# A change to a kernel

A Trainium2 kernel in raw Bass. Each change is traced through the code before it is run; then its result is given, and at the end why.

## The inputs

From the reference program:

~~~python
D_MODEL = 2048
BATCH = 1
SEQ = 512
DEPTH = 1
CHUNK = 64
Q_BLOCK = 128
SB_HEADS = 8
SB_HEAD_DIM = 128
SB_WIDTH = SB_HEADS * SB_HEAD_DIM
SA_HEADS = 8
SA_HEAD_DIM = 128
SA_WIDTH = SA_HEADS * SA_HEAD_DIM
IDX_HEADS = 16
IDX_DIM = 64
TOPK_MAX = 256
RMS_EPS = 1e-6
IN_WIDTH = 4 * SB_WIDTH + 4 * SA_WIDTH + IDX_HEADS * IDX_DIM + IDX_DIM + IDX_HEADS + 2 * D_MODEL
kernel_name = "hybrid_stickbreak_dsa_gated_block"
_drawn_inputs = setup_inputs
def setup_inputs(seed: int = 0) -> dict:
    key = jax.random.key(seed)
    ks = jax.random.split(key, 7)
    x = jax.random.normal(ks[0], (BATCH, SEQ, D_MODEL), jnp.float32)
    norm_gain = 1.0 + 0.01 * jax.random.normal(ks[1], (DEPTH, D_MODEL), jnp.float32)
    w_in = jax.random.normal(ks[2], (DEPTH, D_MODEL, IN_WIDTH), jnp.float32) * D_MODEL ** -0.5
    w_branch_sb = jax.random.normal(ks[3], (DEPTH, SB_WIDTH, D_MODEL), jnp.float32) * SB_WIDTH ** -0.5
    w_branch_sa = jax.random.normal(ks[4], (DEPTH, SA_WIDTH, D_MODEL), jnp.float32) * SA_WIDTH ** -0.5
    w_out = jax.random.normal(ks[5], (DEPTH, D_MODEL, D_MODEL), jnp.float32) * D_MODEL ** -0.5
    final_norm_gain = 1.0 + 0.01 * jax.random.normal(ks[6], (D_MODEL,), jnp.float32)
    return {"x": x, "norm_gain": norm_gain, "w_in": w_in, "w_branch_sb": w_branch_sb,
            "w_branch_sa": w_branch_sa, "w_out": w_out, "final_norm_gain": final_norm_gain}
def setup_inputs(seed=0):
    import zlib
    import numpy as np
    out = dict(_drawn_inputs(seed))
    spreads = {}
    factors = {'norm_gain': 3.462, 'final_norm_gain': 5.574}
    for name, (base, spread) in spreads.items():
        noise = np.random.default_rng([zlib.crc32(name.encode()), seed]).standard_normal(out[name].shape)
        drawn = base * np.exp(spread * noise) if base else spread * noise
        out[name] = __import__('jax').numpy.asarray(drawn.astype(out[name].dtype))
    for name, factor in factors.items():
        out[name] = (out[name] * factor).astype(out[name].dtype)
    return out
~~~

## The kernel

This version passes the check below. Parts that the changes do not touch are left out, as marked.

~~~python
from contextlib import ExitStack
import concourse.bass as bass
from concourse import mybir
D_MODEL, SEQ = 2048, 512
HEADS, HD = 8, 128
IDX_HEADS, IDX_DIM = 16, 64
TOPK = min(256, SEQ // 4)
EPS = 1e-6
P = 128
QT = SEQ // P
KT = D_MODEL // P
CW = 512
NS = KT // 2
RING = 4
LEAD = 2
BIG = 1e30
HIDDEN, TAKEN = -3.0e38, -3.4e38
COL_SB = 0
COL_QIX = 8 * HEADS * HD
COL_KIX = COL_QIX + IDX_HEADS * IDX_DIM
KW = IDX_DIM + IDX_HEADS
COL_GATE = COL_KIX + KW
C_QIX, C_SB, C_SA, C_GATE, C_BRANCH, C_OUT, C_END = 0, 2, 10, 18, 26, 30, 34
WK = [SEQ - P * i for i in range(QT)]
OK = [sum(WK[:i]) for i in range(QT)]
WQ = [P * (i + 1) for i in range(QT)]
OQ = [sum(WQ[:i]) for i in range(QT)]
TRI = sum(WK)
SMALL = 1024
def build(nc, x, norm_gain, w_in, w_branch_sb, w_branch_sa, w_out, final_gain, out):
    F, R, I = mybir.dt.float32, mybir.dt.float32r, mybir.dt.int32
    ALU, ACT, AX = mybir.AluOpType, mybir.ActivationFunctionType, mybir.AxisListType
    ds = bass.ds
    place = {}
    def at(name, shape, dt, offset):
        return nc.alloc_sbuf_tensor_at(name, [P] + shape, dt, offset=offset)
    top = [(nc.sbuf_base + 31) // 32 * 32]
    def region(name, size):
        place[name] = top[0]
        top[0] += size
        return place[name]
    TILE = 4 * SEQ
# ... lines 43 to 53 left out
    u_hi = at("u_hi", [KT, SEQ], R, place["u_hi"])
    u_lo = at("u_lo", [KT, SEQ], R, place["u_lo"])
    hres = at("hres", [QT, D_MODEL], F, place["u_hi"])
    area = at("area", [32, SEQ], F, place["area"])
    area_r = at("area_r", [32, SEQ], R, place["area"])
    xs = at("xs", [QT, D_MODEL], F, place["area"])
    half = place["area"] + 16 * TILE
    ixw = at("ixw", [KT, KW], F, half)
    ixw_hi = at("ixw_hi", [KT, KW], R, half + 4 * KT * KW)
    ixw_lo = at("ixw_lo", [KT, KW], R, half + 8 * KT * KW)
    stage = at("stage", [2, 2, CW], F, place["stage"])
    w_hi = at("w_hi", [RING, 2, CW], R, place["w_hi"])
# ... lines 66 to 72 left out
    full = at("full", [2, SEQ], F, w2)
    eb = at("eb", [2, SEQ], F, w2 + 2 * TILE)
    v_t = at("v_t", [SEQ], F, w2 + 3 * TILE)
    og = at("og", [SEQ], F, w2 + 4 * TILE)
    gain = at("gain", [D_MODEL], F, work)
    junk = at("junk", [D_MODEL], F, work + 4 * TILE)
    kix_hi = at("kix_hi", [SEQ], R, work)
    kix_lo = at("kix_lo", [SEQ], R, work + TILE)
    kw_t = at("kw_t", [SEQ], F, work + 2 * TILE)
    relu = at("relu", [2, SEQ], F, work + 8 * TILE)
    score = at("score", [2, SEQ], F, work + 10 * TILE)
    dist_i = at("dist_i", [TRI], I, work + 3 * TILE)
    o_in = at("o_in", [HEADS, SEQ], F, work)
# ... lines 86 to 90 left out
    ident = at("ident", [P], F, place["const"])
# ... lines 92 to 94 left out
    before = at("before", [P], F, place["const"] + 16 * P)
# ... lines 96 to 106 left out
    ss, var, root, rinv, tmp, rstd = [small(n, [QT]) for n in ("ss", "var", "root", "rinv", "tmp", "rstd")]
# ... lines 108 to 110 left out
    proj = [nc.alloc_psum_tensor(f"proj{i}", [P, CW], F) for i in range(4)]
    attn = [nc.alloc_psum_tensor(f"attn{i}", [P, CW], F) for i in range(4)]
    o_dram = nc.dram_tensor("o_scratch", (2 * HEADS, P, SEQ), F, kind="Internal").ap()
# ... lines 114 to 119 left out
    def sem(name):
        return nc.alloc_semaphore(name)
    strip_loaded = [sem("strip_loaded0"), sem("strip_loaded1")]
    strip_hi, strip_lo, strip_used = sem("strip_hi"), sem("strip_lo"), sem("strip_used")
    proj_done, proj_free = sem("proj_done"), sem("proj_free")
    x_loaded = [sem(f"x_loaded{i}") for i in range(QT)]
    gain_loaded, ixw_loaded, consts, masks = sem("gain_loaded"), sem("ixw_loaded"), sem("consts"), sem("masks")
    sumsq, norm_step, rooted, xn_ready = sem("sumsq"), sem("norm_step"), sem("rooted"), sem("xn_ready")
    xt_done, u_hi_ready, u_lo_ready = sem("xt_done"), sem("u_hi_ready"), sem("u_lo_ready")
    ixw_hi_ready, ixw_lo_ready, kw_done, kw_copied = sem("ixw_hi_ready"), sem("ixw_lo_ready"), sem("kw_done"), sem("kw_copied")
    kix_hi_ready, kix_lo_ready, kix_both = sem("kix_hi_ready"), sem("kix_lo_ready"), sem("kix_both")
    wix_turned, wix_ready, dist_ready, far_ready = sem("wix_turned"), sem("wix_ready"), sem("dist_ready"), sem("far_ready")
    qix_hi_ready = sem("qix_hi_ready")
    dots_done, relu_ready, relu_used, pick_step = sem("dots_done"), sem("relu_ready"), sem("relu_used"), sem("pick_step")
    v_staged, qk_hi, qk_lo = sem("v_staged"), sem("qk_hi"), sem("qk_lo")
    v_turned, v_hi, v_lo = sem("v_turned"), sem("v_hi"), sem("v_lo")
    z_done, e_step, e_ready, sp_step, sp_ready = sem("z_done"), sem("e_step"), sem("e_ready"), sem("sp_step"), sem("sp_ready")
    sp_hi, sp_lo, c_done = sem("sp_hi"), sem("sp_lo"), sem("c_done")
    w_full, w_low, av_done = sem("w_full"), sem("w_low"), sem("av_done")
    gate_exp, silu_step, o_ready, o_stored = sem("gate_exp"), sem("silu_step"), sem("o_ready"), sem("o_stored")
    lg_ready, max_ready, p_exp, inv_ready, p_ready = sem("lg_ready"), sem("max_ready"), sem("p_exp"), sem("inv_ready"), sem("p_ready")
    pt_done, pt_hi = sem("pt_done"), sem("pt_hi")
    sig_step = sem("sig_step")
    o_loaded = [sem(f"o_loaded{i}") for i in range(4)]
    o_hi, o_lo = sem("o_hi"), sem("o_lo")
    branch_sa_done, attn_free, mix_step, mix_ready, mix_hi, mix_lo = (
        sem("branch_sa_done"), sem("attn_free"), sem("mix_step"), sem("mix_ready"), sem("mix_hi"), sem("mix_lo"))
    res_loaded, fgain_loaded, h_ready, sq_done, y_stored = (
        sem("res_loaded"), sem("fgain_loaded"), sem("h_ready"), sem("sq_done"), sem("y_stored"))
    y_ready = [sem("y_ready_even"), sem("y_ready_odd")]
    hg_ready = sem("hg_ready")
    SCALE = float(HD) ** -0.5
    def bank_done(eng, c, e, strips=NS, done=proj_done, m=None):
        if e < 3:
            eng.wait_ge(done, (c if m is None else m) * 3 + (e + 1))
        else:
            eng.wait_ge(strip_used, c * NS + strips)
    block = nc.Block()
    with block:
        @block.sync
        def _(sp):
            for i in range(QT):
                sp.dma_start(xs[:, i, :], x_rows[i]).then_inc(x_loaded[i], 16)
            sp.dma_start(ixw[:, :, :], win[:, :, COL_KIX:COL_KIX + KW]).then_inc(ixw_loaded, 16)
            def load_strip(c, s, src):
                if not (isinstance(c, int) and NS * c + s < 2):
                    sp.wait_ge(strip_lo, c * NS + (s - 1))
                sp.dma_start(stage[:, s % 2, :, :], src).then_inc(strip_loaded[s % 2], 16)
            def load_chunk(c, source, col):
                for s in range(NS):
                    load_strip(c, s, source(s)[:, :, ds(col, CW)] if not isinstance(col, int)
                               else source(s)[:, :, col:col + CW])
            def rows(w):
                return lambda s: w[:, 2 * s:2 * s + 2, :]
            def branch_rows(s):
                return (wsb if s < NS // 2 else wsa)[:, 2 * (s % (NS // 2)):2 * (s % (NS // 2)) + 2, :]
            for c in range(C_QIX, C_SB):
                load_chunk(c, rows(win), COL_QIX + CW * c)
            with sp.Fori(C_SB, C_GATE) as c:
                load_chunk(c, rows(win), c * CW - C_SB * CW)
            with sp.Fori(C_GATE, C_BRANCH) as c:
                load_chunk(c, rows(win), c * CW + (COL_GATE - C_GATE * CW))
            with sp.Fori(C_BRANCH, C_OUT) as c:
                load_chunk(c, branch_rows, c * CW - C_BRANCH * CW)
            with sp.Fori(C_OUT, C_END) as c:
                load_chunk(c, rows(wout), c * CW - C_OUT * CW)
            for i in range(QT):
                sp.wait_ge(y_ready[i % 2], i // 2 + 1)
                sp.dma_start(out_rows[i], hres[:, i, :]).then_inc(y_stored, 16)
            sp.wait_ge(y_stored, 16 * QT)
        @block.gpsimd
        def _(pool):
            g = nc.gpsimd
            pool.dma_start(gain[:, :], norm_gain[0:1, :].to_broadcast([P, D_MODEL])
                           ).then_inc(gain_loaded, 16)
            g.memset(ident[:, :], 0.0).then_inc(consts, 1)
            g.memset(before[:, :], 1.0).then_inc(consts, 1)
            g.memset(cst[:, 0, :], 0.0).then_inc(consts, 1)
            g.memset(cst[:, 1, :], -1.0).then_inc(consts, 1)
            pool.wait_ge(consts, 4)
            g.affine_select(out=ident[:, :], in_=ident[:, :], compare_op=ALU.not_equal, fill=1.0,
                            base=0, pattern=[[-1, P]], channel_multiplier=1).then_inc(masks, 1)
            g.affine_select(out=before[:, :], in_=before[:, :], compare_op=ALU.is_gt, fill=0.0,
                            base=0, pattern=[[1, P]], channel_multiplier=-1).then_inc(masks, 1)
            g.affine_select(out=cst[:, 0, :], in_=cst[:, 0, :], compare_op=ALU.is_gt, fill=-1.0,
                            base=0, pattern=[[1, P]], channel_multiplier=-1).then_inc(masks, 1)
            pool.wait_ge(u_lo_ready, 4 * QT)
            for i in range(QT):
                g.iota(dist_i[:, OQ[i]:OQ[i] + WQ[i]], pattern=[[-1, WQ[i]]], base=P * i,
                       channel_multiplier=1).then_inc(dist_ready, 1)
            pool.wait_ge(kix_lo_ready, 1)
            pool.dma_start(kix_hi[IDX_DIM:P, :], kix_hi[0:IDX_DIM, :]).then_inc(kix_both, 16)
            pool.dma_start(kix_lo[IDX_DIM:P, :], kix_lo[0:IDX_DIM, :]).then_inc(kix_both, 16)
            def head(hh, v_slot, store):
                g.tensor_copy(v_t[:, :], area[:, ds(v_slot, 1), :]).then_inc(v_staged, 1)
                pool.wait_ge(o_ready, hh + 1)
                pool.dma_start(store, og[:, :]).then_inc(o_stored, 16)
                pool.wait_ge(o_stored, hh * 16 + 16)
            pool.wait_ge(proj_free, 4 * C_SA)
            pool.wait_ge(far_ready, QT)
            with pool.Fori(0, HEADS) as n:
                head(n, n + 2 * HEADS, o_dram[ds(n, 1)].rearrange("a p s -> p (a s)"))
            pool.wait_ge(proj_free, 4 * C_GATE)
            with pool.Fori(0, 2) as a:
                with pool.Fori(0, 4) as b:
                    n = a * 4 + b
                    head(n + HEADS, b * 8 + a + 4, o_dram[ds(n + HEADS, 1)].rearrange("a p s -> p (a s)"))
            pool.wait_ge(av_done, 2 * HEADS)
            pool.wait_ge(o_stored, 16 * 2 * HEADS)
            for j in range(4):
                if j >= 2:
                    pool.wait_ge(o_lo, 4 * (j - 1))
                pool.dma_start(o_in[:, 4 * (j % 2):4 * (j % 2) + 4, :],
                               o_dram[4 * j:4 * j + 4].rearrange("a p s -> p a s")).then_inc(o_loaded[j], 16)
            pool.wait_ge(strip_used, NS * C_OUT)
            pool.dma_start(hres[:, :, :], x[0].rearrange("(i p) d -> p i d", p=P)).then_inc(res_loaded, 16)
            pool.dma_start(fgain[:, :], final_gain.rearrange("(a d) -> a d", a=1).to_broadcast([P, D_MODEL])
                           ).then_inc(fgain_loaded, 16)
        @block.scalar
        def _(act):
            A = nc.scalar.activation
            def split_hi(c, s):
                if isinstance(c, int) and NS * c + s >= NS * C_END:
                    return
                act.wait_ge(strip_loaded[s % 2], c * (16 * NS // 2) + 16 * (s // 2 + 1))
                if not (isinstance(c, int) and NS * c + s < RING):
                    act.wait_ge(strip_used, c * NS + (s - RING + 1))
                A(w_hi[:, s % RING, :, :], stage[:, s % 2, :, :], ACT.Copy).then_inc(strip_hi, 1)
            def chunk(c, steps=()):
                for s in range(NS):
                    split_hi(c, s + LEAD)
                    if s < len(steps) and steps[s]:
                        steps[s]()
            def apart():
                act.nop(nofuse=True)
            def evacuate(c, dst, func=ACT.Copy, scale=1.0):
                for e in range(4):
                    bank_done(act, c, e)
                    apart()
                    A(dst(e), proj[e][:, :], func, scale=scale).then_inc(proj_free, 1)
            def start_sq(i):
                act.wait_ge(x_loaded[i], 16)
                A(junk[:, :], xs[:, i, :], ACT.Square, accum_out=ss[:, i:i + 1]).then_inc(sumsq, 1)
            start_sq(0)
            for i in range(QT):
                act.wait_ge(norm_step, 6 * i + 1)
                A(root[:, i:i + 1], var[:, i:i + 1], ACT.Sqrt).then_inc(rooted, 1)
                if i + 1 < QT:
                    start_sq(i + 1)
                for j in range(4):
                    act.wait_ge(xt_done, 4 * i + j + 1)
                    A(u_hi[:, 4 * j:4 * j + 4, P * i:P * i + P],
                      attn[j][:, :].rearrange("p (t s) -> p t s", t=4), ACT.Copy).then_inc(u_hi_ready, 1)
                if i == 0:
                    act.wait_ge(ixw_loaded, 16)
                    A(ixw_hi[:, :, :], ixw[:, :, :], ACT.Copy).then_inc(ixw_hi_ready, 1)
                if i == 2:
                    for s in range(LEAD):
                        split_hi(0, s)
            act.wait_ge(kw_done, 1)
            A(kix_hi[0:IDX_DIM, :], proj[0][0:IDX_DIM, :], ACT.Copy).then_inc(kix_hi_ready, 1)
            A(kw_t[0:KW, :], proj[0][0:KW, :], ACT.Copy).then_inc(kw_copied, 1)
            act.wait_ge(dist_ready, QT)
            A(far[:, :], dist_i[:, :], ACT.Abs).then_inc(far_ready, 1)
            for c in range(C_QIX, C_SB):
                chunk(c)
                for e in range(4):
                    bank_done(act, c, e)
                    A(area_r[:, 16 + 4 * c + e, :], proj[e][:, :], ACT.Copy).then_inc(qix_hi_ready, 1)
            def relu_step(qi, s):
                def f():
                    for h in (2 * s, 2 * s + 1):
                        n = IDX_HEADS * (qi - 1) + h
                        act.wait_ge(dots_done, n + 1)
                        if n >= 2:
                            act.wait_ge(relu_used, n - 1)
                        A(relu[:, n % 2, 0:WQ[qi]], attn[h % 4][:, 0:WQ[qi]], ACT.Relu).then_inc(relu_ready, 1)
                return f
            for c in range(C_SB, C_SB + 4):
                qi = c - C_SB + 1
                chunk(c, [relu_step(qi, s) for s in range(NS)] if qi < QT else ())
                evacuate(c, lambda e: area[:, 4 * (c - C_SB) + e, :])
            with act.Fori(C_SB + 4, C_SA) as c:
                chunk(c)
                evacuate(c, lambda e: area[:, ds(c * 4 + (e - 4 * C_SB), 1), :])
            def stage_qk(hh, q_slot, k_slot):
                def f():
                    act.wait_ge(strip_used, hh * NS + (NS * C_SA - NS + 3))
                    apart()
                    A(qh[:, :], area[:, ds(q_slot, 1), :], ACT.Copy, scale=SCALE).then_inc(qk_hi, 1)
                    A(kh[:, :], area[:, ds(k_slot, 1), :], ACT.Copy).then_inc(qk_hi, 1)
                return f
            def v_high(hh):
                act.wait_ge(v_turned, hh + 1)
                A(vh[:, :], attn[3][:, :], ACT.Copy).then_inc(v_hi, 1)
            def gate_exp_z(hh, z_slot):
                act.wait_ge(v_staged, hh + 1)
                apart()
                A(og[:, :], area[:, ds(z_slot, 1), :], ACT.Exp, scale=-1.0).then_inc(gate_exp, 1)
            def sb_steps(n):
                def e_tile(i):
# ... lines 321 to 368 left out
            def sa_steps(n, slot):
                hh = n + HEADS
                def probs(i):
                    act.wait_ge(max_ready, n * 4 + i + 1)
                    t = p_sa[:, OQ[i]:OQ[i] + WQ[i]]
                    A(t, t, ACT.Exp, bias=nmax[:, i:i + 1],
                      accum_out=psum_p[:, i:i + 1]).then_inc(p_exp, 1)
                def turned_high(i):
                    if i == 0:
                        act.wait_ge(pt_done, n * 4 + 4)
                    A(x_hi[:, OK[i]:OK[i] + WK[i]], attn[i][:, 0:WK[i]], ACT.Copy).then_inc(pt_hi, 1)
                def s2():
                    probs(0)
                    probs(1)
                def s3():
                    probs(2)
                    probs(3)
                def s5():
                    for i in range(QT):
                        turned_high(i)
                return [stage_qk(hh, slot(0), slot(1)), lambda: v_high(hh), s2, s3,
                        lambda: gate_exp_z(hh, slot(3)), s5]
            with act.Fori(0, 2) as a:
                with act.Fori(0, 4) as b:
                    n = a * 4 + b
                    chunk(n + C_GATE, sa_steps(n, lambda kind: b * 8 + a + 2 * kind))
                    act.wait_ge(v_staged, n + HEADS + 1)
                    act.wait_ge(qk_lo, n * 2 + 2 * HEADS + 2)
                    act.wait_ge(silu_step, n * 3 + 3 * HEADS + 3)
                    evacuate(n + C_GATE, lambda e: area[:, ds(b * 8 + a + 2 * e, 1), :], ACT.Exp, -1.0)
            def o_high(ts):
                def f():
                    for t in ts:
                        if t % 4 == 0:
                            act.wait_ge(o_loaded[t // 4], 16)
                        if t == 0:
                            act.wait_ge(strip_used, NS * C_BRANCH)
                        A(u_hi[:, t, :], o_in[:, t % HEADS, :], ACT.Copy).then_inc(o_hi, 1)
                return f
            def mix_high(c):
                for e in range(4):
                    d = c * 4 + (e - 4 * C_BRANCH)
                    act.wait_ge(mix_ready, d + 1)
                    apart()
                    A(area_r[:, ds(d * 2, 1), :], mix[:, e, :], ACT.Copy).then_inc(mix_hi, 1)
            o_high(range(0, 8))()
            chunk(C_BRANCH, [None, o_high(range(8, 12)), o_high(range(12, 16))])
            for e in range(4):
                act.wait_ge(mix_ready, e + 1)
                A(area_r[:, 2 * e, :], mix[:, e, :], ACT.Copy).then_inc(mix_hi, 1)
            with act.Fori(C_BRANCH + 1, C_OUT) as c:
                chunk(c)
                mix_high(c)
            def squares(c):
                m = c - C_OUT
                for i in range(QT):
                    act.wait_ge(h_ready, m * 4 + i + 1)
                    src = hres[:, i, CW * m:CW * m + CW] if isinstance(c, int) else hres[:, i, ds(m * CW, CW)]
                    acc = ssq[:, i, m:m + 1] if isinstance(c, int) else ssq[:, i, ds(m, 1)]
                    if m:
                        act.wait_ge(sq_done, m * 4 + i - 3)
                    A(junk2[:, i, :], src, ACT.Square, accum_out=acc).then_inc(sq_done, 1)
            for c in range(C_OUT, C_END):
                chunk(c)
                squares(c)
            act.wait_ge(norm_step, 6 * QT + 2)
            A(root[:, :], var[:, :], ACT.Sqrt).then_inc(rooted, 1)
            act.wait_ge(norm_step, 6 * QT + 7)
            for i in range(1, QT, 2):
                act.wait_ge(hg_ready, 4 * QT)
                A(hres[:, i, :], hres[:, i, :], ACT.Copy, scale=rstd[:, i:i + 1]).then_inc(y_ready[1], 1)
        @block.vector
        def _(dve):
            V = nc.vector
            def split_lo(c, s):
                if isinstance(c, int) and NS * c + s >= NS * C_END:
                    return
                dve.wait_ge(strip_hi, c * NS + (s + 1))
                V.tensor_tensor(w_lo[:, s % RING, :, :], stage[:, s % 2, :, :],
                                w_hi[:, s % RING, :, :].bitcast(F), ALU.subtract).then_inc(strip_lo, 1)
            def chunk(c, steps=()):
                for s in range(NS):
                    split_lo(c, s + LEAD)
                    if s < len(steps) and steps[s]:
                        steps[s]()
            def rsqrt(cols, k, first):
                def step(ins):
                    ins.then_inc(norm_step, 1)
                v_, r_, t_, y_, s_ = (t[:, cols] for t in (var, root, tmp, rinv, ss))
                step(V.tensor_scalar(v_, s_, 1.0 / D_MODEL, EPS, ALU.mult, ALU.add))
                dve.wait_ge(rooted, k)
                step(V.reciprocal(y_, r_))
                dve.wait_ge(norm_step, first + 2)
                step(V.tensor_tensor(t_, y_, y_, ALU.mult))
                dve.wait_ge(norm_step, first + 3)
                step(V.tensor_tensor(t_, t_, v_, ALU.mult))
                dve.wait_ge(norm_step, first + 4)
                step(V.tensor_scalar(t_, t_, -0.5, 1.5, ALU.mult, ALU.add))
                dve.wait_ge(norm_step, first + 5)
                step(V.tensor_tensor(rstd[:, cols], y_, t_, ALU.mult))
            for h in range(HEADS):
                V.memset(slope[:, h:h + 1], -(2.0 ** (-8.0 * (h + 1) / HEADS)))
            dve.wait_ge(masks, 3)
            V.tensor_scalar(big_ident[:, :], ident[:, :], BIG, None, ALU.mult)
            V.tensor_copy(neg_tri[:, :], cst[:, 0, :])
            V.tensor_copy(neg_one[:, :], cst[:, 1, :]).then_inc(consts, 1)
            dve.wait_ge(gain_loaded, 16)
            for i in range(QT):
                dve.wait_ge(sumsq, i + 1)
                rsqrt(slice(i, i + 1), i + 1, 6 * i)
                dve.wait_ge(norm_step, 6 * i + 6)
                V.scalar_tensor_tensor(xs[:, i, :], xs[:, i, :], rstd[:, i:i + 1], gain[:, :],
                                       ALU.mult, ALU.mult).then_inc(xn_ready, 1)
                for j in range(4):
                    dve.wait_ge(u_hi_ready, 4 * i + j + 1)
                    V.tensor_tensor(u_lo[:, 4 * j:4 * j + 4, P * i:P * i + P],
                                    attn[j][:, :].rearrange("p (t s) -> p t s", t=4),
                                    u_hi[:, 4 * j:4 * j + 4, P * i:P * i + P].bitcast(F),
                                    ALU.subtract).then_inc(u_lo_ready, 1)
                if i == 0:
                    dve.wait_ge(ixw_hi_ready, 1)
                    V.tensor_tensor(ixw_lo[:, :, :], ixw[:, :, :], ixw_hi[:, :, :].bitcast(F),
                                    ALU.subtract).then_inc(ixw_lo_ready, 1)
                if i == 2:
                    for s in range(LEAD):
                        split_lo(0, s)
            dve.wait_ge(kix_hi_ready, 1)
            dve.wait_ge(kw_copied, 1)
            V.tensor_tensor(kix_lo[0:IDX_DIM, :], proj[0][0:IDX_DIM, :], kix_hi[0:IDX_DIM, :].bitcast(F),
                            ALU.subtract).then_inc(kix_lo_ready, 1)
            dve.wait_ge(far_ready, 1)
            V.memset(far[0:P // 2, P // 2:P], BIG)
            dve.wait_ge(wix_turned, 1)
            V.tensor_scalar(wix[:, :, :],
                            attn[0][:, 0:QT * KW].rearrange("p (i e) -> p i e", i=QT)[:, :, IDX_DIM:KW],
                            IDX_HEADS ** -0.5 * IDX_DIM ** -0.5, None, ALU.mult).then_inc(wix_ready, 1)
            for c in range(C_QIX, C_SB):
                chunk(c)
                for e in range(4):
                    dve.wait_ge(qix_hi_ready, 4 * c + e + 1)
                    V.tensor_tensor(area_r[:, 24 + 4 * c + e, :], proj[e][:, :],
                                    area_r[:, 16 + 4 * c + e, :].bitcast(F), ALU.subtract).then_inc(proj_free, 1)
            def score_step(qi, s):
                w = WQ[qi]
                acc = score[:, qi % 2, 0:w]
# ... lines 514 to 528 left out
            ROUNDS = TOPK // 8
            PICK = 2 * ROUNDS + 2
# ... lines 531 to 547 left out
                    def f():
                        if qi >= 2:
                            for r in range(ROUNDS // NS):
                                pick_round(qi - 1, ROUNDS // NS * s + r)
                        if qi < QT:
                            score_step(qi, s)
# ... lines 554 to 558 left out
                def f():
                    dve.wait_ge(qk_hi, hh * 2 + 2)
                    V.scalar_tensor_tensor(ql[:, :], area[:, ds(q_slot, 1), :], SCALE, qh[:, :].bitcast(F),
                                           ALU.mult, ALU.subtract).then_inc(qk_lo, 1)
                    V.tensor_tensor(kl[:, :], area[:, ds(k_slot, 1), :], kh[:, :].bitcast(F),
                                    ALU.subtract).then_inc(qk_lo, 1)
# ... lines 565 to 622 left out
            def sa_steps(n, slot):
                hh = n + HEADS
                def logits(i):
                    w = WQ[i]
                    t = p_sa[:, OQ[i]:OQ[i] + w]
                    dve.wait_ge(z_done, hh * 4 + i + 1)
                    V.scalar_tensor_tensor(t, far[:, OQ[i]:OQ[i] + w], slope[:, ds(n, 1)], attn[i][:, 0:w],
                                           ALU.mult, ALU.add).then_inc(lg_ready, 1)
                    dve.wait_ge(lg_ready, n * 4 + i + 1)
                    V.tensor_reduce(nmax[:, i:i + 1], t, AX.X, ALU.max, negate=True).then_inc(max_ready, 1)
                def normalize(i):
                    dve.wait_ge(p_exp, n * 4 + i + 1)
                    V.reciprocal(pinv[:, i:i + 1], psum_p[:, i:i + 1]).then_inc(inv_ready, 1)
                    dve.wait_ge(inv_ready, n * 4 + i + 1)
                    t = p_sa[:, OQ[i]:OQ[i] + WQ[i]]
                    V.tensor_scalar(t, t, pinv[:, i:i + 1], None, ALU.mult).then_inc(p_ready, 1)
                def turned_low(i):
                    dve.wait_ge(pt_hi, n * 4 + i + 1)
                    V.tensor_tensor(x_lo[:, OK[i]:OK[i] + WK[i]], attn[i][:, 0:WK[i]],
                                    x_hi[:, OK[i]:OK[i] + WK[i]].bitcast(F), ALU.subtract).then_inc(w_low, 1)
                def s1():
                    v_low(hh)
                    logits(0)
                    logits(1)
                def s2():
                    logits(2)
                    logits(3)
                def s3():
                    normalize(0)
                    normalize(1)
                def s4():
                    normalize(2)
                    normalize(3)
                    silu(hh, slot(3))
                def s5():
                    for i in range(QT):
                        turned_low(i)
                return [qk_low(hh, slot(0), slot(1)), s1, s2, s3, s4, s5, None, lambda: gated(hh)]
            dve.wait_ge(far_ready, QT)
            with dve.Fori(0, 2) as a:
                with dve.Fori(0, 4) as b:
                    n = a * 4 + b
                    chunk(n + C_GATE, sa_steps(n, lambda kind: b * 8 + a + 2 * kind))
                    for e in range(4):
                        t = area[:, ds(b * 8 + a + 2 * e, 1), :]
                        dve.wait_ge(proj_free, n * 4 + 4 * C_GATE + e + 1)
                        V.tensor_scalar(t, t, 1.0, None, ALU.add).then_inc(sig_step, 1)
                        dve.wait_ge(sig_step, n * 8 + 2 * e + 1)
                        dve.nop(nofuse=True)
                        V.reciprocal(t, t).then_inc(sig_step, 1)
            def o_low(ts):
                def f():
                    for t in ts:
                        dve.wait_ge(o_hi, t + 1)
                        V.tensor_tensor(u_lo[:, t, :], o_in[:, t % HEADS, :], u_hi[:, t, :].bitcast(F),
                                        ALU.subtract).then_inc(o_lo, 1)
                return f
            def slot_of(c, e, lo):
                if isinstance(c, int):
                    return slice(8 * (c - C_BRANCH) + 2 * e + lo, 8 * (c - C_BRANCH) + 2 * e + lo + 1)
                return ds(c * 8 + (2 * e + lo - 8 * C_BRANCH), 1)
            def mix_sb(c):
                m = c - C_BRANCH
                def f():
                    for e in range(4):
                        bank_done(dve, c, e, strips=NS // 2)
                        V.tensor_tensor(mix[:, e, :], proj[e][:, :], area[:, slot_of(c, e, 0), :],
                                        ALU.mult).then_inc(proj_free, 1)
                return f
            def mix_both(c):
                m = c - C_BRANCH
                for e in range(4):
                    bank_done(dve, c, e, done=branch_sa_done, m=m)
                    if not (isinstance(c, int) and e == 0):
                        dve.wait_ge(mix_ready, m * 4 + e)
                    V.tensor_tensor(mix_sa[:, :], attn[e][:, :], area[:, slot_of(c, e, 1), :],
                                    ALU.mult).then_inc(attn_free, 1)
                    dve.wait_ge(attn_free, m * 4 + e + 1)
                    if e == 0:
                        dve.wait_ge(proj_free, c * 4 + 4)
                    V.tensor_tensor(mix[:, e, :], mix[:, e, :], mix_sa[:, :], ALU.add).then_inc(mix_ready, 1)
                for e in range(4):
                    dve.wait_ge(mix_hi, m * 4 + e + 1)
                    V.tensor_tensor(area_r[:, slot_of(c, e, 1), :], mix[:, e, :],
                                    area_r[:, slot_of(c, e, 0), :].bitcast(F), ALU.subtract).then_inc(mix_lo, 1)
            dve.wait_ge(sig_step, 8 * HEADS)
            o_low(range(0, 8))()
            chunk(C_BRANCH, [None, o_low(range(8, 12)), o_low(range(12, 16)), None, None, mix_sb(C_BRANCH)])
            mix_both(C_BRANCH)
            with dve.Fori(C_BRANCH + 1, C_OUT) as c:
                chunk(c, [None, None, None, None, None, mix_sb(c)])
                mix_both(c)
            def residual(c):
                m = c - C_OUT
                sl = slice(CW * m, CW * m + CW) if isinstance(c, int) else ds(m * CW, CW)
                for i in range(QT):
                    t = hres[:, i, sl]
                    bank_done(dve, c, i)
                    V.tensor_tensor(t, proj[i][:, :], t, ALU.add).then_inc(h_ready, 1)
                for i in range(QT):
                    t = hres[:, i, sl]
                    dve.wait_ge(sq_done, m * 4 + i + 1)
                    V.tensor_tensor(t, t, fgain[:, sl], ALU.mult).then_inc(hg_ready, 1)
            for c in range(C_OUT, C_END):
                chunk(c)
# ... lines 728 to 740 left out
        def _(pe):
            def mm3(out_, a_hi, a_lo, b_hi, b_lo, start, stop, free=False):
                nc.tensor.matmul(out_, a_hi, b_hi, start=start, stop=False, skip_group_check=free)
                nc.tensor.matmul(out_, a_hi, b_lo, start=False, stop=False, skip_group_check=free)
                return nc.tensor.matmul(out_, a_lo, b_hi, start=False, stop=stop, skip_group_check=free)
# ... lines 746 to 764 left out
            def chunk(c, steps=(), tokens=False, ready=None):
                def bank_free(e):
                    if tokens and not isinstance(c, int):
                        pe.wait_ge(h_ready, c * 4 + (e - 3 - 4 * C_OUT))
                    elif not (isinstance(c, int) and c == 0):
                        pe.wait_ge(proj_free, c * 4 + (e - 3))
                    elif e == 0:
                        pe.wait_ge(kix_lo_ready, 1)
                for s in range(NS):
                    if ready:
                        ready(s)
                    strip(c, s, s == 0, s == NS - 1, tokens, free_of=bank_free)
                    if s < len(steps) and steps[s]:
                        steps[s]()
            pe.wait_ge(masks, 1)
            for i in range(QT):
                pe.wait_ge(xn_ready, i + 1)
                for j in range(4):
                    if i > 0:
                        pe.wait_ge(u_lo_ready, 4 * (i - 1) + j + 1)
                    for t in range(4):
                        k = 4 * j + t
                        m = nc.tensor.transpose(attn[j][:, P * t:P * t + P], xs[:, i, P * k:P * k + P], ident[:, :])
                    m.then_inc(xt_done, 1)
            pe.wait_ge(ixw_lo_ready, 1)
            pe.wait_ge(u_lo_ready, 4 * QT)
            for t in range(KT):
                m = mm3(proj[0][0:KW, :], ixw_hi[:, t, :], ixw_lo[:, t, :], u_hi[:, t, :], u_lo[:, t, :],
                        t == 0, t == KT - 1)
            m.then_inc(kw_done, 1)
            pe.wait_ge(kw_copied, 1)
            for i in range(QT):
                m = nc.tensor.transpose(attn[0][:, KW * i:KW * i + KW], kw_t[0:KW, P * i:P * i + P],
                                        ident[0:KW, 0:KW])
            m.then_inc(wix_turned, 1)
            for c in range(C_QIX, C_SB):
                chunk(c)
            def dots(qi, s):
                def f():
                    for h in (2 * s, 2 * s + 1):
                        n = IDX_HEADS * (qi - 1) + h
                        if n == 0:
                            pe.wait_ge(kix_both, 32)
                            pe.wait_ge(wix_ready, 1)
                            pe.wait_ge(proj_free, 4 * C_SB)
                        if n >= 4:
                            pe.wait_ge(relu_ready, n - 3)
                        b = IDX_DIM * (h % 2)
                        q = slice(P * qi, P * qi + P)
                        w = WQ[qi]
                        mm3(attn[h % 4][:, 0:w], area_r[b:b + IDX_DIM, 16 + h // 2, q],
                            area_r[b:b + IDX_DIM, 24 + h // 2, q],
                            kix_hi[b:b + IDX_DIM, 0:w], kix_lo[b:b + IDX_DIM, 0:w], True, True).then_inc(dots_done, 1)
                return f
            for c in range(C_SB, C_SB + 4):
# ... lines 820 to 864 left out
            def sa_steps(n):
                hh = n + HEADS
                def lg(i):
                    q = slice(P * i, P * i + P)
                    mm3(attn[i][:, 0:WQ[i]], qh[:, q], ql[:, q], kh[:, 0:WQ[i]], kl[:, 0:WQ[i]],
                        True, True).then_inc(z_done, 1)
                def s0():
                    turn_v(hh)
                    pe.wait_ge(qk_lo, hh * 2 + 2)
                    for i in range(3):
                        lg(i)
                def s1():
                    pe.wait_ge(v_lo, hh + 1)
                    lg(3)
                def s4():
                    pe.wait_ge(p_ready, n * 4 + 4)
                    for i in range(QT):
                        for q in range(i, QT):
                            m = nc.tensor.transpose(attn[i][:, P * (q - i):P * (q - i) + P],
                                                    p_sa[:, OQ[q] + P * i:OQ[q] + P * i + P], ident[:, :])
                        m.then_inc(pt_done, 1)
                return [s0, s1, None, None, s4, None, lambda: times_v(hh)]
# ... lines 887 to 913 left out
_INS = ["x", "norm_gain", "w_in", "w_branch_sb", "w_branch_sa", "w_out", "final_norm_gain"]
def kernel(**inputs):
# ... lines 916 to 921 left out
    for name in _INS:
        a = np.ascontiguousarray(inputs[name])
        arrays[f"in_{name}"] = a
        args.append(nc.dram_tensor(f"in_{name}", a.shape, mybir.dt.from_np(a.dtype), kind="ExternalInput").ap())
    args.append(nc.dram_tensor("out_h", (1, SEQ, D_MODEL), mybir.dt.float32, kind="ExternalOutput").ap())
# ... lines 927 to 930 left out
~~~

## The check

Each version is built for the chip and then run in the instruction-level simulator with its race detector on. The run must end, and the outputs must be finite and agree with the reference within bounds. A version can fail by a data race, a semaphore race, a deadlock, NaN or inf, wrong values, a read of memory that it has not written, or a refusal by the build. The simulator fills memory that was never written with NaN and refuses most reads of bytes that still belong to an earlier tile. The race detector takes semaphore waits and drains, with what follows from them, as order. Queue order serves between TensorE's matmuls and transposes, except in the row-tile case below; on another engine it does not order a compute instruction's write after an earlier compute instruction's read, whatever the distance. It also counts as data races, when nothing orders them, two engines on one PSUM bank and 32-partition quadrant, reads included; two matmuls from different row tiles of one tiling mode into one bank and quadrant; and two Pool instructions in which different Q7 cores both read or both write the same 16 partitions, the cores being counted from each operand's start partition. A wait on an engine's compute instruction covers its earlier compute instructions. Most reads of SBUF or PSUM bytes last written under another tensor's name are refused, padding included.

## Change 1, to the kernel above

~~~diff
--- before.py
+++ after.py
@@ -76,6 +76,7 @@
     og = at("og", [SEQ], F, w2 + 4 * TILE)
     gain = at("gain", [D_MODEL], F, work)
     junk = at("junk", [D_MODEL], F, work + 4 * TILE)
+    xg = at("xg", [QT, D_MODEL], F, place["w_hi"])
     kix_hi = at("kix_hi", [SEQ], R, work)
     kix_lo = at("kix_lo", [SEQ], R, work + TILE)
     kw_t = at("kw_t", [SEQ], F, work + 2 * TILE)
@@ -124,7 +125,7 @@
     proj_done, proj_free = sem("proj_done"), sem("proj_free")
     x_loaded = [sem(f"x_loaded{i}") for i in range(QT)]
     gain_loaded, ixw_loaded, consts, masks = sem("gain_loaded"), sem("ixw_loaded"), sem("consts"), sem("masks")
-    sumsq, norm_step, rooted, xn_ready = sem("sumsq"), sem("norm_step"), sem("rooted"), sem("xn_ready")
+    xg_ready, sumsq, norm_step, rooted, xn_ready = sem("xg_ready"), sem("sumsq"), sem("norm_step"), sem("rooted"), sem("xn_ready")
     xt_done, u_hi_ready, u_lo_ready = sem("xt_done"), sem("u_hi_ready"), sem("u_lo_ready")
     ixw_hi_ready, ixw_lo_ready, kw_done, kw_copied = sem("ixw_hi_ready"), sem("ixw_lo_ready"), sem("kw_done"), sem("kw_copied")
     kix_hi_ready, kix_lo_ready, kix_both = sem("kix_hi_ready"), sem("kix_lo_ready"), sem("kix_both")
@@ -139,7 +140,7 @@
     gate_exp, silu_step, o_ready, o_stored = sem("gate_exp"), sem("silu_step"), sem("o_ready"), sem("o_stored")
     lg_ready, max_ready, p_exp, inv_ready, p_ready = sem("lg_ready"), sem("max_ready"), sem("p_exp"), sem("inv_ready"), sem("p_ready")
     pt_done, pt_hi = sem("pt_done"), sem("pt_hi")
-    sig_step = sem("sig_step")
+    sigmoid_ready = sem("sigmoid_ready")
     o_loaded = [sem(f"o_loaded{i}") for i in range(4)]
     o_hi, o_lo = sem("o_hi"), sem("o_lo")
     branch_sa_done, attn_free, mix_step, mix_ready, mix_hi, mix_lo = (
@@ -160,6 +161,9 @@
         def _(sp):
             for i in range(QT):
                 sp.dma_start(xs[:, i, :], x_rows[i]).then_inc(x_loaded[i], 16)
+                if i == 0:
+                    sp.dma_start(gain[:, :], norm_gain[0:1, :].to_broadcast([P, D_MODEL])
+                                 ).then_inc(gain_loaded, 16)
             sp.dma_start(ixw[:, :, :], win[:, :, COL_KIX:COL_KIX + KW]).then_inc(ixw_loaded, 16)
             def load_strip(c, s, src):
                 if not (isinstance(c, int) and NS * c + s < 2):
@@ -190,8 +194,6 @@
         @block.gpsimd
         def _(pool):
             g = nc.gpsimd
-            pool.dma_start(gain[:, :], norm_gain[0:1, :].to_broadcast([P, D_MODEL])
-                           ).then_inc(gain_loaded, 16)
             g.memset(ident[:, :], 0.0).then_inc(consts, 1)
             g.memset(before[:, :], 1.0).then_inc(consts, 1)
             g.memset(cst[:, 0, :], 0.0).then_inc(consts, 1)
@@ -203,7 +205,11 @@
                             base=0, pattern=[[1, P]], channel_multiplier=-1).then_inc(masks, 1)
             g.affine_select(out=cst[:, 0, :], in_=cst[:, 0, :], compare_op=ALU.is_gt, fill=-1.0,
                             base=0, pattern=[[1, P]], channel_multiplier=-1).then_inc(masks, 1)
-            pool.wait_ge(u_lo_ready, 4 * QT)
+            pool.wait_ge(gain_loaded, 16)
+            for i in range(QT):
+                pool.wait_ge(x_loaded[i], 16)
+                g.tensor_tensor(xg[:, i, :], xs[:, i, :], gain[:, :], ALU.mult).then_inc(xg_ready, 1)
+            pool.wait_ge(sumsq, QT)
             for i in range(QT):
                 g.iota(dist_i[:, OQ[i]:OQ[i] + WQ[i]], pattern=[[-1, WQ[i]]], base=P * i,
                        channel_multiplier=1).then_inc(dist_ready, 1)
@@ -252,35 +258,37 @@
                         steps[s]()
             def apart():
                 act.nop(nofuse=True)
-            def evacuate(c, dst, func=ACT.Copy, scale=1.0):
+            def evacuate(c, dst):
                 for e in range(4):
                     bank_done(act, c, e)
                     apart()
-                    A(dst(e), proj[e][:, :], func, scale=scale).then_inc(proj_free, 1)
-            def start_sq(i):
-                act.wait_ge(x_loaded[i], 16)
-                A(junk[:, :], xs[:, i, :], ACT.Square, accum_out=ss[:, i:i + 1]).then_inc(sumsq, 1)
-            start_sq(0)
-            for i in range(QT):
-                act.wait_ge(norm_step, 6 * i + 1)
-                A(root[:, i:i + 1], var[:, i:i + 1], ACT.Sqrt).then_inc(rooted, 1)
-                if i + 1 < QT:
-                    start_sq(i + 1)
+                    A(dst(e), proj[e][:, :], ACT.Copy).then_inc(proj_free, 1)
+            def turned_u_high(i):
                 for j in range(4):
                     act.wait_ge(xt_done, 4 * i + j + 1)
                     A(u_hi[:, 4 * j:4 * j + 4, P * i:P * i + P],
                       attn[j][:, :].rearrange("p (t s) -> p t s", t=4), ACT.Copy).then_inc(u_hi_ready, 1)
-                if i == 0:
-                    act.wait_ge(ixw_loaded, 16)
-                    A(ixw_hi[:, :, :], ixw[:, :, :], ACT.Copy).then_inc(ixw_hi_ready, 1)
-                if i == 2:
-                    for s in range(LEAD):
-                        split_hi(0, s)
+            for i in range(QT):
+                act.wait_ge(x_loaded[i], 16)
+                if i:
+                    act.wait_ge(sumsq, i)
+                A(junk[:, :], xs[:, i, :], ACT.Square, accum_out=ss[:, i:i + 1]).then_inc(sumsq, 1)
+                act.wait_ge(norm_step, 6 * i + 1)
+                A(root[:, i:i + 1], var[:, i:i + 1], ACT.Sqrt).then_inc(rooted, 1)
+                if i:
+                    turned_u_high(i - 1)
+            act.wait_ge(ixw_loaded, 16)
+            A(ixw_hi[:, :, :], ixw[:, :, :], ACT.Copy).then_inc(ixw_hi_ready, 1)
+            turned_u_high(QT - 1)
+            act.wait_ge(xt_done, 4 * QT)
+            for s in range(LEAD):
+                split_hi(0, s)
             act.wait_ge(kw_done, 1)
-            A(kix_hi[0:IDX_DIM, :], proj[0][0:IDX_DIM, :], ACT.Copy).then_inc(kix_hi_ready, 1)
-            A(kw_t[0:KW, :], proj[0][0:KW, :], ACT.Copy).then_inc(kw_copied, 1)
+            A(kix_hi[0:IDX_DIM, :], proj[3][0:IDX_DIM, :], ACT.Copy).then_inc(kix_hi_ready, 1)
+            A(kw_t[0:KW, :], proj[3][0:KW, :], ACT.Copy).then_inc(kw_copied, 1)
             act.wait_ge(dist_ready, QT)
             A(far[:, :], dist_i[:, :], ACT.Abs).then_inc(far_ready, 1)
+            nc.scalar.preload_act_table_set("natural_log_exp_and_others")
             for c in range(C_QIX, C_SB):
                 chunk(c)
                 for e in range(4):
@@ -297,8 +305,10 @@
                 return f
             for c in range(C_SB, C_SB + 4):
                 qi = c - C_SB + 1
-                chunk(c, [relu_step(qi, s) for s in range(NS)] if qi < QT else ())
+                chunk(c, [relu_step(qi, s) for s in range(NS - 1)] if qi < QT else ())
                 evacuate(c, lambda e: area[:, 4 * (c - C_SB) + e, :])
+                if qi < QT:
+                    relu_step(qi, NS - 1)()
             with act.Fori(C_SB + 4, C_SA) as c:
                 chunk(c)
                 evacuate(c, lambda e: area[:, ds(c * 4 + (e - 4 * C_SB), 1), :])
@@ -395,7 +405,7 @@
                     act.wait_ge(v_staged, n + HEADS + 1)
                     act.wait_ge(qk_lo, n * 2 + 2 * HEADS + 2)
                     act.wait_ge(silu_step, n * 3 + 3 * HEADS + 3)
-                    evacuate(n + C_GATE, lambda e: area[:, ds(b * 8 + a + 2 * e, 1), :], ACT.Exp, -1.0)
+                    evacuate(n + C_GATE, lambda e: area[:, ds(b * 8 + a + 2 * e, 1), :])
             def o_high(ts):
                 def f():
                     for t in ts:
@@ -405,6 +415,14 @@
                             act.wait_ge(strip_used, NS * C_BRANCH)
                         A(u_hi[:, t, :], o_in[:, t % HEADS, :], ACT.Copy).then_inc(o_hi, 1)
                 return f
+            def sigmoid_steps(c):
+                def f(e):
+                    def g():
+                        t = area[:, 8 * (c - C_BRANCH) + 2 * e:8 * (c - C_BRANCH) + 2 * e + 2, :] \
+                            if isinstance(c, int) else area[:, ds(c * 8 + (2 * e - 8 * C_BRANCH), 2), :]
+                        A(t, t, ACT.Sigmoid).then_inc(sigmoid_ready, 1)
+                    return g
+                return [f(e) for e in range(4)]
             def mix_high(c):
                 for e in range(4):
                     d = c * 4 + (e - 4 * C_BRANCH)
@@ -412,12 +430,12 @@
                     apart()
                     A(area_r[:, ds(d * 2, 1), :], mix[:, e, :], ACT.Copy).then_inc(mix_hi, 1)
             o_high(range(0, 8))()
-            chunk(C_BRANCH, [None, o_high(range(8, 12)), o_high(range(12, 16))])
+            chunk(C_BRANCH, [o_high(range(8, 12)), o_high(range(12, 16))] + sigmoid_steps(C_BRANCH))
             for e in range(4):
                 act.wait_ge(mix_ready, e + 1)
                 A(area_r[:, 2 * e, :], mix[:, e, :], ACT.Copy).then_inc(mix_hi, 1)
             with act.Fori(C_BRANCH + 1, C_OUT) as c:
-                chunk(c)
+                chunk(c, sigmoid_steps(c))
                 mix_high(c)
             def squares(c):
                 m = c - C_OUT
@@ -472,29 +490,30 @@
             V.tensor_scalar(big_ident[:, :], ident[:, :], BIG, None, ALU.mult)
             V.tensor_copy(neg_tri[:, :], cst[:, 0, :])
             V.tensor_copy(neg_one[:, :], cst[:, 1, :]).then_inc(consts, 1)
-            dve.wait_ge(gain_loaded, 16)
-            for i in range(QT):
-                dve.wait_ge(sumsq, i + 1)
-                rsqrt(slice(i, i + 1), i + 1, 6 * i)
-                dve.wait_ge(norm_step, 6 * i + 6)
-                V.scalar_tensor_tensor(xs[:, i, :], xs[:, i, :], rstd[:, i:i + 1], gain[:, :],
-                                       ALU.mult, ALU.mult).then_inc(xn_ready, 1)
+            def turned_u_low(i):
                 for j in range(4):
                     dve.wait_ge(u_hi_ready, 4 * i + j + 1)
                     V.tensor_tensor(u_lo[:, 4 * j:4 * j + 4, P * i:P * i + P],
                                     attn[j][:, :].rearrange("p (t s) -> p t s", t=4),
                                     u_hi[:, 4 * j:4 * j + 4, P * i:P * i + P].bitcast(F),
                                     ALU.subtract).then_inc(u_lo_ready, 1)
-                if i == 0:
-                    dve.wait_ge(ixw_hi_ready, 1)
-                    V.tensor_tensor(ixw_lo[:, :, :], ixw[:, :, :], ixw_hi[:, :, :].bitcast(F),
-                                    ALU.subtract).then_inc(ixw_lo_ready, 1)
-                if i == 2:
-                    for s in range(LEAD):
-                        split_lo(0, s)
+            for i in range(QT):
+                dve.wait_ge(sumsq, i + 1)
+                rsqrt(slice(i, i + 1), i + 1, 6 * i)
+                dve.wait_ge(norm_step, 6 * i + 6)
+                dve.wait_ge(xg_ready, i + 1)
+                V.tensor_scalar(xg[:, i, :], xg[:, i, :], rstd[:, i:i + 1], None, ALU.mult).then_inc(xn_ready, 1)
+                if i:
+                    turned_u_low(i - 1)
+            dve.wait_ge(ixw_hi_ready, 1)
+            V.tensor_tensor(ixw_lo[:, :, :], ixw[:, :, :], ixw_hi[:, :, :].bitcast(F),
+                            ALU.subtract).then_inc(ixw_lo_ready, 1)
+            turned_u_low(QT - 1)
+            for s in range(LEAD):
+                split_lo(0, s)
             dve.wait_ge(kix_hi_ready, 1)
             dve.wait_ge(kw_copied, 1)
-            V.tensor_tensor(kix_lo[0:IDX_DIM, :], proj[0][0:IDX_DIM, :], kix_hi[0:IDX_DIM, :].bitcast(F),
+            V.tensor_tensor(kix_lo[0:IDX_DIM, :], proj[3][0:IDX_DIM, :], kix_hi[0:IDX_DIM, :].bitcast(F),
                             ALU.subtract).then_inc(kix_lo_ready, 1)
             dve.wait_ge(far_ready, 1)
             V.memset(far[0:P // 2, P // 2:P], BIG)
@@ -663,13 +682,6 @@
                 with dve.Fori(0, 4) as b:
                     n = a * 4 + b
                     chunk(n + C_GATE, sa_steps(n, lambda kind: b * 8 + a + 2 * kind))
-                    for e in range(4):
-                        t = area[:, ds(b * 8 + a + 2 * e, 1), :]
-                        dve.wait_ge(proj_free, n * 4 + 4 * C_GATE + e + 1)
-                        V.tensor_scalar(t, t, 1.0, None, ALU.add).then_inc(sig_step, 1)
-                        dve.wait_ge(sig_step, n * 8 + 2 * e + 1)
-                        dve.nop(nofuse=True)
-                        V.reciprocal(t, t).then_inc(sig_step, 1)
             def o_low(ts):
                 def f():
                     for t in ts:
@@ -686,6 +698,7 @@
                 def f():
                     for e in range(4):
                         bank_done(dve, c, e, strips=NS // 2)
+                        dve.wait_ge(sigmoid_ready, m * 4 + e + 1)
                         V.tensor_tensor(mix[:, e, :], proj[e][:, :], area[:, slot_of(c, e, 0), :],
                                         ALU.mult).then_inc(proj_free, 1)
                 return f
@@ -705,9 +718,8 @@
                     dve.wait_ge(mix_hi, m * 4 + e + 1)
                     V.tensor_tensor(area_r[:, slot_of(c, e, 1), :], mix[:, e, :],
                                     area_r[:, slot_of(c, e, 0), :].bitcast(F), ALU.subtract).then_inc(mix_lo, 1)
-            dve.wait_ge(sig_step, 8 * HEADS)
             o_low(range(0, 8))()
-            chunk(C_BRANCH, [None, o_low(range(8, 12)), o_low(range(12, 16)), None, None, mix_sb(C_BRANCH)])
+            chunk(C_BRANCH, [o_low(range(8, 12)), o_low(range(12, 16)), None, None, None, mix_sb(C_BRANCH)])
             mix_both(C_BRANCH)
             with dve.Fori(C_BRANCH + 1, C_OUT) as c:
                 chunk(c, [None, None, None, None, None, mix_sb(c)])
@@ -768,7 +780,7 @@
                         pe.wait_ge(h_ready, c * 4 + (e - 3 - 4 * C_OUT))
                     elif not (isinstance(c, int) and c == 0):
                         pe.wait_ge(proj_free, c * 4 + (e - 3))
-                    elif e == 0:
+                    elif e == 3:
                         pe.wait_ge(kix_lo_ready, 1)
                 for s in range(NS):
                     if ready:
@@ -784,20 +796,23 @@
                         pe.wait_ge(u_lo_ready, 4 * (i - 1) + j + 1)
                     for t in range(4):
                         k = 4 * j + t
-                        m = nc.tensor.transpose(attn[j][:, P * t:P * t + P], xs[:, i, P * k:P * k + P], ident[:, :])
+                        m = nc.tensor.transpose(attn[j][:, P * t:P * t + P], xg[:, i, P * k:P * k + P], ident[:, :])
                     m.then_inc(xt_done, 1)
             pe.wait_ge(ixw_lo_ready, 1)
-            pe.wait_ge(u_lo_ready, 4 * QT)
             for t in range(KT):
-                m = mm3(proj[0][0:KW, :], ixw_hi[:, t, :], ixw_lo[:, t, :], u_hi[:, t, :], u_lo[:, t, :],
+                if t % 4 == 0:
+                    pe.wait_ge(u_lo_ready, 4 * (QT - 1) + t // 4 + 1)
+                m = mm3(proj[3][0:KW, :], ixw_hi[:, t, :], ixw_lo[:, t, :], u_hi[:, t, :], u_lo[:, t, :],
                         t == 0, t == KT - 1)
             m.then_inc(kw_done, 1)
-            pe.wait_ge(kw_copied, 1)
-            for i in range(QT):
-                m = nc.tensor.transpose(attn[0][:, KW * i:KW * i + KW], kw_t[0:KW, P * i:P * i + P],
-                                        ident[0:KW, 0:KW])
-            m.then_inc(wix_turned, 1)
-            for c in range(C_QIX, C_SB):
+            def turn_wix():
+                pe.wait_ge(kw_copied, 1)
+                for i in range(QT):
+                    m = nc.tensor.transpose(attn[0][:, KW * i:KW * i + KW], kw_t[0:KW, P * i:P * i + P],
+                                            ident[0:KW, 0:KW])
+                m.then_inc(wix_turned, 1)
+            chunk(C_QIX, [turn_wix])
+            for c in range(C_QIX + 1, C_SB):
                 chunk(c)
             def dots(qi, s):
                 def f():
~~~

### Trace

1. The hunks, in order.
   - `xg` is placed on `place["w_hi"]`, QT x D_MODEL fp32 (32768 B per partition). Semaphore `xg_ready` is new, and `sigmoid_ready` replaces `sig_step`.
   - The `gain` load moves from the Pool queue to SP.
   - Pool gains four `tensor_tensor` into `xg`. Its wait before the iotas changes from `u_lo_ready, 4 * QT` to `sumsq, QT`.
   - ACT: the norm loop is skewed by one, the kix/kw copies read `proj[3]`, a table preload is added, the last relu step follows `evacuate`, gate chunks are evacuated raw, and Sigmoid steps are added.
   - DVE: the norm scales `xg` in place, the sigmoid arithmetic is removed, `mix_sb` waits on `sigmoid_ready`, and `o_low` shifts a step.
   - PE: transposes read `xg`, kw goes to `proj[3]`, waits on `u_lo_ready` are finer, and `turn_wix` moves into chunk 0.

2. Who writes `xg` before its readers? Pool writes `xg[:, i, :]` from `xs` and `gain` after `gain_loaded` 16 and `x_loaded[i]` 16. DVE waits `xg_ready, i + 1`, scales in place and increments `xn_ready`. PE waits `xn_ready, i + 1`. Two SBUF inputs and an SBUF output are legal on Pool. The chain is closed.

3. `xg` shares bytes with the weight ring: `w_hi` is 4*2*512*4 = 16384 B, and `xg` runs 16384 B past it. The address of `w_lo` is left out. The first ring write is ACT's `split_hi(0, 0)`, after `act.wait_ge(xt_done, 4 * QT)`, which covers all PE reads of `xg`. DVE's `split_lo(0, s)` waits `strip_hi`, so it comes later. These rewrites are ordered.

4. Now the earlier iotas. With TILE = 2048, `gain` is bytes 0 to 8191 of `work`, `junk` is 8192 to 16383, and `dist_i` starts at 3*2048 = 6144 with TRI = 1280 words, ending at 11263. So `dist_i` overlaps the last 2048 B of `gain` and the first 3072 B of `junk`. Does `pool.wait_ge(sumsq, QT)` cover both?
   - `junk`: `sumsq` 4 means all four Squares are complete. Covered.
   - `gain`: its readers are now Pool's own `g.tensor_tensor(xg[:, i, :], xs[:, i, :], gain[:, :], ALU.mult)`, and each reads all 8192 B.

5. What does `sumsq` 4 imply about those reads? ACT's Square for i=3 waits `x_loaded[3]` and `sumsq` 3. Earlier, in trip 2, ACT waited `norm_step` 13, the DVE's var step of trip 2. DVE reached that after trip 1, where it waited `xg_ready` 2. ACT's `turned_u_high(1)` waits `xt_done` 8, needing `xn_ready` 2, again `xg_ready` 2. Nothing on the path needs 3 or 4; DVE waits for `xg_ready` 3 only after the root of trip 2, and ACT does not wait on that result before Square 3. So Pool's multiplies i=0 and i=1 are known complete, but i=2 and i=3 are not.

6. Could Pool's own order close it? The iota for i=0 writes `dist_i[:, 0:128]`, bytes 6144 to 6655, which multiplies 2 and 3 read as `gain` elements 1536 to 1663. The iota for i=1 writes words 128 to 383, and the one for i=2 starts at word 384, still inside `gain` up to word 511. is restated with the check's own condition: The check states that queue order outside TensorE does not order a compute instruction's write after an earlier compute instruction's read, whatever the distance. The Trainium skill's GPSIMD reference also says completion of one Pool instruction does not hold back the next. No `xg_ready` wait or drain stands between them. The old code had the `gain` readers on DVE and waited `u_lo_ready` 16, behind the last of them. The write into `gain` is therefore unordered with the reads of multiplies 2 and 3, on every schedule.

7. The skewed norm loop, checked for a cycle. In trip i, ACT does Square, root, then `turned_u_high(i - 1)`; DVE does rsqrt, the scale, then `turned_u_low(i - 1)`. For i=1: root 1 needs `norm_step` 7, issued before DVE waits for `u_hi_ready` 1. PE transposes tile 1 after `u_lo_ready` 1 to 4. Trip 3 has the same shape, with the tails afterwards. No cycle.

8. `proj[3]` for kw: mm3 needs `u_lo_ready` 13, 14, 15, 16 at t = 0, 4, 8, 12. Chunk 0 waits `kix_lo_ready` at e == 3, and DVE issues kix_lo after `kw_copied`, so both ACT reads are done. `turn_wix` writes `attn[0]` after `u_lo_ready` 16 and `kw_copied`. `strip` is left out. Strip 0's inputs come from `split_hi`/`split_lo(0, s)`, ahead of the `kw_done` and `kix_hi_ready` waits, so this part progresses.

9. `kix_hi` and `kw_t` overwrite `gain` bytes 0 to 6143 after `kw_done`, which follows all transposes, hence `xn_ready` 4 and `xg_ready` 4. That overlap is ordered, unlike `dist_i`.

10. Last relu after `evacuate`: for qi=1, PE's dots h=14 and 15 wait `relu_ready` 11 and 12, given by relus up to h=11. `evacuate` needs `strip_used` for strip 7, fed by `split_lo(c, 5)`, before any score step that needs relu 14. It cannot stall.

11. Sigmoid reads what ACT evacuated itself. The first is at s=2 of chunk 26, after `split_hi(26, 4)` waited `strip_used` 209. That strip's banks need `proj_free` 101 to 104, given `sb_free` is called per bank in the left-out `strip`. Slots 8m+2e and 8m+2e+1 for m, e = 0..3 cover all 32. `mix_sb` waits `sigmoid_ready, m * 4 + e + 1`, so both slots of each pair are ready, and `mix_both` follows. In the Fori these writes have no `apart()`; nothing printed states what it guards, so no finding rests on it.

12. `o_high(range(8, 12))` at s=0 waits `o_loaded[2]`, whose load waits `o_lo` 4 from DVE's `o_low(range(0, 8))`, issued before DVE's chunk. `o_loaded[3]` waits `o_lo` 8, from the same block. No deadlock.

13. Weighing: the one fault found is the Pool iota writes into `dist_i` over `gain` bytes still being read by Pool multiplies 2 and 3. It does not depend on timing, since no chain from those multiplies reaches the iotas, and it comes early in the kernel. Values might well come out right, but the race detector is expected to report a write after an unordered read. The forecast is a data race.

Verdict before the run: it fails with a data race (chance of passing: 7 in 100).

### Result

The version failed with a data race.

~~~text
RaceCondition: Single-core race (core 0)
WRITE(dist_i_82) without proper synchronization with prior op READ(gain_74) which is Pool instruction #16, but this WRITE is only synchronized with Pool instructions through #14.
Prior Instruction I-454 :  PL TensorTensor wait:S[x_loaded3]>=16 out=[dt.float32@xg_76_set+6144:[[8192, 128], [1, 2048]]] in=[dt.float32@xs_54_set+6144:[[8192, 128], [1, 2048]], dt.float32@gain_74_set:[[2048, 128], [1, 2048]]] op=AluOpType.mult  update:S[xg_ready]++1
Current Instruction I-456 :  PL Iota wait:S[sumsq]>=4 out=[dt.int32@dist_i_82_set:[[1280, 128], [1, 128]]] pattern=[[-1, 128]] base=0 channel_multiplier=1  update:S[dist_ready]++1
~~~

## Trying a fix

Steps 4 to 6 found it: Iota I-456 writes `dist_i_82` over `gain_74`, still read by TensorTensor I-454, Pool #16, while `sumsq` 4 synchronizes Pool only through #14. The repair must add Pool's own `xg_ready` 4; `sumsq` stays for `junk`.

~~~diff
--- before.py
+++ after.py
@@ -210,4 +210,5 @@
                 pool.wait_ge(x_loaded[i], 16)
                 g.tensor_tensor(xg[:, i, :], xs[:, i, :], gain[:, :], ALU.mult).then_inc(xg_ready, 1)
+            pool.wait_ge(xg_ready, QT)
             pool.wait_ge(sumsq, QT)
             for i in range(QT):
~~~

Each of the four multiplies increments `xg_ready`, so count 4 means every Pool read of `gain` has finished before any iota, and `sumsq` 4 still covers `junk`. The multiplies depend only on loads, so no new cycle or semaphore count arises. What remains is a fault hidden by this early stop: the placement of `xg` past `w_hi`, the Sigmoid steps or the table preload. A pass is more likely than not. Chance of passing: 82 in 100.

The patched version passed the check.

The run confirms that the added wait ends the race; it was not run on a chip. It cures the fault in the checker's terms. "The repair must add" goes too far: a drain between the multiplies and the iotas would also serve, since the check takes drains as order. Given up is any overlap of the iotas with the last two multiplies. Naming `xg` past `w_hi` touched on left-out placement.

## Why change 1 failed

The deciding rule comes from the check: outside TensorE, queue order does not order a compute instruction's write after an earlier compute instruction's read. Before change 1 `gain` was read on DVE, and the wait on `u_lo_ready, 4 * QT` lay behind the last of those reads. The change moved the reads to Pool and the wait to an ACT count.

On a chip only the checker seems to object. The Trainium skill's GPSIMD reference has a core start the next instruction once it finishes its share of the last, and warns about partitions served by a different core. Here `gain`, `xg`, `xs` and `dist_i` all start at partition 0, so each core overwrites only what it has read itself. Not run on a chip.

The trace in hindsight. The forecast was right, and steps 5 and 6 decided it. Step 10 is false in "fed by `split_lo(c, 5)`": strip 7 is fed by `split_lo(c, 7)`, called at s = 5 with LEAD 2. Its ordering claim also leans on `score_step`, which is partly left out. Step 9 is inexact: `kix_hi` and `kw_t` cover bytes 0 to 2047 and 4096 to 6143 of `gain`, and bytes 2048 to 4095 belong to `kix_lo`, whose partitions 0 to 63 DVE writes after `kix_hi_ready` and whose other partitions a DMA fills after `kix_lo_ready`, so that overlap is ordered too. Steps 3, 8 and 11 touch the left-out `w_lo` address and `strip`. The patched version keeps every other edit of change 1, so in the simulator the `xg` overlap, `proj[3]`, the moved relu step and the Sigmoid without `apart()` passed together; none was tested alone.

To carry over. When readers of a buffer move to another engine or the wait before a write aliasing it is weakened, count which reads the semaphore value waited for proves complete. For this checker the writing engine's own earlier reads count too, except on TensorE: its queue order does not cover them, but a drain does, or a wait that proves them complete, directly or through other engines.
